# A change to a kernel

A Trainium2 kernel in Tile. Each change is traced through the code before it is run; then its result is given, and at the end why.

## The inputs

From the reference program:

~~~python
D_MODEL = 1024
BATCH = 1
SEQ = 512
DEPTH = 2
D_FF = 2816
EPS = 1e-6
N_EVEN = (DEPTH + 1) // 2
N_ODD = DEPTH // 2
GLA_HEADS = 4
GLA_VAL = D_MODEL // 2
GLA_DV = GLA_VAL // GLA_HEADS
GLA_DK = GLA_DV // 2
GLA_KEY = GLA_HEADS * GLA_DK
GLA_GATE_RANK = 16
GLA_TAU = 16.0
GLA_CHUNK = 64
POOL_WINDOWS = (2, 4, 8, 16)
POOL_GROUPS = 4
POOL_WIDTH = D_MODEL // 2
POOL_GDIM = POOL_WIDTH // POOL_GROUPS
IN0_WIDTH = 2 * GLA_KEY + 2 * GLA_VAL + GLA_GATE_RANK + POOL_WIDTH
NSA_HDIM = 64
NSA_HEADS = D_MODEL // NSA_HDIM
NSA_KV_GROUPS = 2
NSA_HPG = NSA_HEADS // NSA_KV_GROUPS
NSA_KV = NSA_KV_GROUPS * NSA_HDIM
CMP_BLOCK = 32
CMP_STRIDE = 16
CMP_HIDDEN = 256
SLC_BLOCK = 64
SLC_TOP = 16
WINDOW = 512
Q_BLOCK = 128
IN1_WIDTH = NSA_HEADS * NSA_HDIM + 6 * NSA_KV + 3 * NSA_HEADS
NEG = -1e30
FORCE = 1e4
kernel_name = "hybrid_gla_pool_nsa_macaron"
_first_inputs = setup_inputs
~~~

The reference program's inputs, by name, type and shape:

~~~text
x: float32 [1, 512, 1024]
norm_ffn1: float32 [2, 1024]
ffn1_wg: float32 [2, 1024, 2816]
ffn1_wu: float32 [2, 1024, 2816]
ffn1_wd: float32 [2, 2816, 1024]
norm_mix: float32 [2, 1024]
norm_ffn2: float32 [2, 1024]
ffn2_wg: float32 [2, 1024, 2816]
ffn2_wu: float32 [2, 1024, 2816]
ffn2_wd: float32 [2, 2816, 1024]
a_w_in: float32 [1, 1024, 2064]
a_gate_w2: float32 [1, 16, 256]
a_gate_b: float32 [1, 256]
a_gla_norm: float32 [1, 128]
a_pool_w: float32 [1, 4, 128, 128]
a_pool_scale: float32 [1, 512]
a_w_out: float32 [1, 1024, 1024]
c_w_in: float32 [1, 1024, 1840]
c_cmp_pe: float32 [1, 32, 64]
c_cmpk_w1: float32 [1, 2048, 256]
c_cmpk_w2: float32 [1, 256, 64]
c_cmpv_w1: float32 [1, 2048, 256]
c_cmpv_w2: float32 [1, 256, 64]
c_w_out: float32 [1, 1024, 1024]
final_norm: float32 [1024]
~~~

## The kernel

This version passes the check below. Parts that the changes do not touch are left out, as marked.

~~~python
from contextlib import ExitStack
import concourse.bass as bass
import concourse.tile as tile
from concourse import mybir
F32 = mybir.dt.float32
F32R = mybir.dt.float32r
BF = mybir.dt.bfloat16
U32 = mybir.dt.uint32
AF = mybir.ActivationFunctionType
OP = mybir.AluOpType
AX = mybir.AxisListType
PSUM = bass.MemoryType.PSUM
T = 512
D = 1024
F = 2816
KB = D // 128
FB = F // 128
PARTS = (8, 7, 7)
EPS = 1e-6
C_GATEB, C_GLAN, C_POOLS, C_VANY, C_ROWM, C_PE, C_W2, C_RC = 56, 58, 59, 63, 64, 66, 82, 338
N_VEC = 402
NRAW = 3
VPART = (0, 3, 6, 8)
def unit_shapes():
    out = []
    def ffn(j):
        f0 = 0
        for p, n in enumerate(PARTS):
            for f in range(f0, f0 + n):
                out.append((("g", j, f), 1024, True))
                out.append((("u", j, f), 1024, True))
            for d in range(KB):
                out.append((("d", j, p, d), n * 128, True))
            f0 += n
    ffn(0)
    out.append((("gr",), 128, True))
    for nm in ("k0", "k1", "q0", "q1"):
        out.append(((nm,), 1024, True))
    for i in range(4):
        out.append((("v", i), 1024, True))
    for i in (3, 2, 1, 0):
        out.append((("p", i), 1024, True))
    for i in range(4):
        out.append((("gg", i), 1024, True))
    for d in range(KB):
        out.append((("ao", d), 1024, True))
    ffn(1)
    ffn(2)
    for nm in ("kc", "vc"):
        out.append(((nm,), 1024, True))
    out.append((("ks",), 1024, True))
    for nx in (("w1", 0, 0), ("w1", 0, 1), ("kw",), ("w1", 0, 2), ("w1", 0, 3), ("qq", 0), ("w1", 1, 0), ("w1", 1, 1),
               ("vsw", 0), ("w1", 1, 2), ("w1", 1, 3), ("vsw", 1), ("vsw", 2)):
        n = 304 * (VPART[nx[1] + 1] - VPART[nx[1]]) if nx[0] == "vsw" else 1024
        out.append((nx, n, nx[0] != "w1"))
    for m in range(1, KB):
        out.append((("qq", m), 1024, True))
    for d in range(KB):
        out.append((("co", d), 1024, True))
    ffn(3)
    return out
def build(tc, a, stages=None):
    nc = tc.nc
    ctx = ExitStack()
    with ctx:
        _build(ctx, tc, nc, a, stages)
def _build(ctx, tc, nc, a, stages):
    if stages is None:
        stages = ("f0", "m0", "f1", "f2", "m1", "f3", "fin")
    pool = lambda name, bufs=1, **kw: tc.tile_pool(name=name, bufs=bufs, **kw)
    cst = ctx.enter_context(pool("cst"))
    res = ctx.enter_context(pool("res"))
    xp = ctx.enter_context(pool("xp", 8))
    wp = ctx.enter_context(pool("wp", 3))
    npl = ctx.enter_context(pool("npl", 1))
    ctx.enter_context(tc.manual_schedule())
    V, S, P, TE = nc.vector, nc.scalar, nc.gpsimd, nc.tensor
    f32 = lambda ap: ap.bitcast(F32)
    h = []
    for k in range(KB):
        t = res.tile([128, T], F32, name=f"h{k}")
        h.append(t)
    vec = cst.tile([128, N_VEC], F32, name="vec")
    ident = cst.tile([128, 128], F32, name="ident")
    ones = cst.tile([128, 128], F32, name="ones")
    mhalf = cst.tile([128, 4], F32, name="mhalf")
    V.memset(ones, 1.0)
    zero = cst.tile([128, 64], F32, name="zero")
    V.memset(zero, 0.0)
    V.memset(mhalf, -0.5)
    ones_r = cst.tile([128, 128], F32R, name="ones_r")
    V.tensor_copy(ones_r, ones)
    warm = cst.tile([1, 1], F32, name="warm")
    S.activation(warm, ones[0:1, 0:1], AF.Silu)
    units = [u for u in unit_shapes()]
    def used(key):
        if key[0] in ("g", "u", "d"):
            return f"f{key[1]}" in stages
        if key[0] in ("kc", "vc", "ks", "kw", "vsw", "w1", "qq", "co"):
            return "m1" in stages
        return "m0" in stages
    offs, off = [], 0
    for key, n, sp in units:
        offs.append(off)
        off += 128 * n
    sel = [i for i, (key, n, sp) in enumerate(units) if used(key)]
    class Stream:
        def __init__(self):
            self.i = self.nd = self.ncv = 0
            self.pool_lo = False
            self.raw, self.hi, self.lo = {}, {}, {}
        def dma_parts(self, parts):
            key, n, sp = units[sel[0]]
            t = wp.tile([128, 1024], F32, name="wr", bufs=NRAW)
            src = bass.AP(tensor=a["wts"].tensor, offset=a["wts"].offset + offs[sel[0]], ap=[[n, 128], [1, n]])
            self.raw[0] = t
            self.nd = 1
            for c in range(parts):
                c = slice(n * c // parts, n * (c + 1) // parts)
                nc.sync.dma_start(t[:, c], src[:, c])
                yield
        def dma(self, upto):
            while self.nd < min(upto, len(sel)):
                j = self.nd
                if j >= NRAW:
                    o = j - NRAW
                    if o >= (self.ncv if units[sel[o]][2] else self.i):
                        return
                key, n, sp = units[sel[j]]
                t = wp.tile([128, 1024], F32, name="wr", bufs=NRAW)
                src = bass.AP(tensor=a["wts"].tensor, offset=a["wts"].offset + offs[sel[j]],
                              ap=[[n, 128], [1, n]])
# ... lines 133 to 135 left out
        def half(self, c0, w=512):
# ... lines 137 to 142 left out
            if sp and c0 < n:
                if c0 == 0:
                    self.hi[j] = wp.tile([128, 1024], F32R, name="wh")
                    self.lo[j] = wp.tile([128, 1024], F32R, name="wl")
                hi, lo, c = self.hi[j], self.lo[j], slice(c0, min(c0 + w, n))
                if key[0] == "gr":
                    q = hi[:, 0:384].rearrange("p (a b) -> p a b", b=48)
# ... lines 150 to 159 left out
        def conv(self, upto):
            while self.ncv < min(upto, len(sel)):
                self.half(0)
                self.half(512)
        def next(self, *key):
            j = self.i
            assert units[sel[j]][0] == key, (units[sel[j]][0], key)
            self.i += 1
            self.dma(j + 1)
            self.conv(j + 1)
            return self.hi.pop(j, None), self.lo.pop(j, None), self.raw.pop(j)
        def pump(self, ahead=2):
            self.dma(self.i + ahead)
            self.conv(self.i + ahead)
            self.dma(self.i + 5)
    W = Stream()
    class Norm:
        def __init__(self, gi):
            self.gi = gi
            self.xh, self.xl = [None] * KB, [None] * KB
            self.ssum = npl.tile([128, T], F32, name="ssum")
            self.n = 0
        def split(self, k):
            g = vec[:, self.gi * 8 + k:self.gi * 8 + k + 1]
            xh = xp.tile([128, T], F32R, name="xh")
            xl = xp.tile([128, T], F32R, name="xl")
            S.activation(xh, h[k], AF.Copy, scale=g)
            V.scalar_tensor_tensor(xl, h[k], g, f32(xh), op0=OP.mult, op1=OP.subtract)
            self.xh[k], self.xl[k] = xh, xl
        def square(self, k, eng=P):
            if self.n == 0:
                S.activation(self.ssum, h[k], AF.Square)
            else:
                sq = npl.tile([128, T], F32, name="sq", bufs=2)
                S.activation(sq, h[k], AF.Square)
                eng.tensor_tensor(self.ssum, self.ssum, sq, op=OP.add)
            self.n += 1
        def add(self, k):
            self.split(k)
            self.square(k)
        def add_final(self, k, c):
            g = vec[:, self.gi * 8 + k:self.gi * 8 + k + 1]
            if k < KB - 1:
                self.square(k)
                S.activation(h[k], h[k], AF.Copy, scale=g)
                return
            if c.start == 0:
                self.last = npl.tile([128, T], F32, name="sq", bufs=2)
                self.hg = npl.tile([128, T], F32, name="rstd")
            S.activation(self.last[:, c], h[k][:, c], AF.Square)
            if c.stop == T:
                V.tensor_scalar(self.hg, h[k], g, None, op0=OP.mult)
        def finish1(self, ps):
            self.rcol = rms_cols(self.ssum, 1.0 / D, ps)
            self.dg = rms_diag(self.rcol)
        def finish2(self, ps):
            self.rstd = rms_rows(self.dg, ps, npl, "rstd", 1)
            return self.rstd
    def rms_cols(ssum, scale, ps):
        for i in range(4):
            TE.matmul(ps[:, i:i + 1], ssum[:, i * 128:(i + 1) * 128], ones[:, 0:1], start=True, stop=True)
        var = npl.tile([128, 4], F32, name="var", bufs=2)
        V.tensor_scalar(var, ps[:, 0:4], scale, EPS, op0=OP.mult, op1=OP.add)
        rc = npl.tile([128, 4], F32, name="rc", bufs=2)
        P.tensor_tensor(rc, var, mhalf, op=OP.pow)
        return rc
    def rms_diag(rc):
        hi = npl.tile([128, T], F32R, name="dgh")
        lo = npl.tile([128, T], F32R, name="dgl")
        dg = npl.tile([128, T], F32, name="sq", bufs=2)
        for i in range(4):
            V.tensor_scalar(dg[:, i * 128:(i + 1) * 128], ident, rc[:, i:i + 1], None, op0=OP.mult)
        S.activation(hi, dg, AF.Copy)
        V.tensor_sub(lo, dg, f32(hi))
        return hi, lo
    def rms_rows(dg, ps, pool_, name, bufs):
        TE.matmul(ps, ones_r, dg[0], start=True, stop=False)
        TE.matmul(ps, ones_r, dg[1], start=False, stop=True)
        t = pool_.tile([128, T], F32, name=name, bufs=bufs)
        S.activation(t, ps, AF.Copy)
        return t
    def mm3(out, wh, wl, xh, xl, first, last):
        TE.matmul(out, wh, xh, start=first, stop=False)
        TE.matmul(out, wh, xl, start=False, stop=False)
        TE.matmul(out, wl, xh, start=False, stop=last)
    def proj(out, w, nm, ncol=128, mid=None):
        hi, lo, _ = w
        for k in range(KB):
            if k == 6 and mid:
                mid()
            mm3(out, hi[:, k * ncol:(k + 1) * ncol], lo[:, k * ncol:(k + 1) * ncol],
                nm.xh[k], nm.xl[k], k == 0, k == KB - 1)
    def ffn(j, nm, nxt, split=True, first=False):
        with ExitStack() as c:
# ... lines 254 to 257 left out
            for p, n in enumerate(PARTS):
                ah, al = [], []
                wait = []
                def gate(pg):
                    t1 = wk.tile([128, T], F32, name="t1")
                    V.tensor_mul(t1, pg, nm.rstd)
                    sg = wk.tile([128, T], F32, name="sg")
                    S.activation(sg, t1, AF.Silu)
                    return sg
                def act(pu, sg):
                    t2 = wk.tile([128, T], F32, name="t2")
                    V.tensor_mul(t2, pu, nm.rstd)
                    av = wk.tile([128, T], F32, name="av")
                    V.tensor_mul(av, sg, t2)
                    ahi = ap_.tile([128, T], F32R, name="ahi")
                    alo = ap_.tile([128, T], F32R, name="alo")
                    S.activation(ahi, av, AF.Copy)
                    V.tensor_sub(alo, av, f32(ahi))
                    ah.append(ahi)
                    al.append(alo)
                def norm(step):
                    pn = ps.tile([128, T], F32, name="pn", bufs=1)
                    if step:
                        nm.finish2(pn)
                    else:
                        nm.finish1(pn)
                f1 = 1 if first else 0
                for f in range(f0, f0 + n):
                    pg = ps.tile([128, T], F32, name="pg")
                    proj(pg, W.next("g", j, f), nm)
                    if f == f1:
                        norm(0)
                    W.pump()
                    sg = gate(pg) if f > f1 else None
                    pu = ps.tile([128, T], F32, name="pu")
                    proj(pu, W.next("u", j, f), nm, mid=(lambda: norm(1)) if f == f1 else None)
                    wait.append((pg, pu, sg))
                    if f < f1:
                        W.pump()
                        for k in range(4, KB):
                            nm.square(k, V)
                        continue
                    for n_, (g_, u_, s_) in enumerate(wait):
                        s_ = s_ or gate(g_)
                        if n_ == 0:
                            W.pump()
                        act(u_, s_)
                    wait = []
                f0 += n
                for d in range(KB):
                    pd = ps.tile([128, T], F32, name="pd")
# ... lines 309 to 313 left out
                    for c in ((slice(0, 256), slice(256, T)) if fin and d == KB - 1 else (slice(0, T),)):
                        V.scalar_tensor_tensor(h[d][:, c], pd[:, c], 0.5, h[d][:, c], op0=OP.mult, op1=OP.add)
                        if fin:
                            nxt.add_final(d, c)
                    if p == len(PARTS) - 1 and split:
                        nxt.add(d)
                    W.pump()
    def mixer0(nm, nxt):
        with ExitStack() as c:
# ... lines 323 to 326 left out
            cmask = sb.tile([128, 128], F32, name="cmask")
            nc.sync.dma_start(cmask, a["gmask"])
            gw2 = sb.tile([48, 256], F32, name="gw2")
            nc.sync.dma_start(gw2, a["gw2"])
            one_c = sb.tile([128, 1], F32, name="one_c")
            V.memset(one_c, 1.0)
            smask = se.tile([128, T], F32, name="smask")
# ... lines 334 to 336 left out
            for i in range(4):
                t = sb.tile([128, T], F32, name=f"attT{i}")
                P.memset(t, 0.0)
                attT.append(t)
            def pj():
                return ps.tile([128, T], F32, name="pj", bufs=2)
            def at():
                return ps.tile([128, T], F32, name="at", bufs=2)
            pgr = ps.tile([128, T], F32, name="po", bufs=3)
            ghl = W.next("gr")[0]
            for k in range(KB):
                TE.matmul(pgr[0:48, :], ghl[:, k * 48:(k + 1) * 48], nm.xh[k], start=k == 0, stop=False,
                          skip_group_check=True)
                TE.matmul(pgr[0:16, :], ghl[:, k * 48:k * 48 + 16], nm.xl[k], start=False, stop=k == KB - 1,
                          skip_group_check=True)
            W.pump()
            nm.finish1(at())
            pk0 = pj()
# ... lines 355 to 357 left out
            grT = se.tile([48, T], F32, name="grT")
            V.tensor_mul(grT, pgr[0:48, :], rstd[0:48, :])
            kT, qT = [], []
            def evac(name, p, scale=None):
                t = se.tile([128, T], F32, name=name)
                if scale is None:
                    V.tensor_mul(t, p, rstd)
                else:
                    V.scalar_tensor_tensor(t, p, scale, rstd, op0=OP.mult, op1=OP.mult)
                return t
            kT.append(evac("kT0", pk0))
            W.pump()
            pk1 = pj()
            proj(pk1, W.next("k1"), nm)
            kT.append(evac("kT1", pk1))
            W.pump()
            bT, eb, enb, kend, qdec, kinv, dec = [], [], [], [], [], [], []
            zz = []
            for b in range(2):
                pz = at()
                TE.matmul(pz, gw2[:, b * 128:(b + 1) * 128], grT, start=True, stop=True)
                z = sb.tile([128, T], F32, name="w", bufs=5)
                S.activation(z, pz, AF.Identity, bias=vec[:, C_GATEB + b:C_GATEB + b + 1])
                na = sb.tile([128, T], F32, name="w", bufs=5)
                V.scalar_tensor_tensor(na, z, -1.0, z, op0=OP.mult, op1=OP.min)
                S.activation(na, na, AF.Exp)
                zz.append((z, na))
            for b in range(2):
                z, na = zz[b]
                S.activation(na, na, AF.Ln, bias=one_c[:, 0:1])
                V.scalar_tensor_tensor(z, z, 0.0, na, op0=OP.min, op1=OP.subtract)
                bt = se.tile([128, T], F32, name=f"bT{b}")
                V.tensor_tensor_scan(bt, smask, z, 0.0, op0=OP.mult, op1=OP.add)
# ... lines 391 to 393 left out
            qT.append(evac("qT0", pq0, 0.125))
            W.pump()
            pq1 = pj()
            proj(pq1, W.next("q1"), nm)
            qT.append(evac("qT1", pq1, 0.125))
            W.pump()
            for b in range(2):
                e = sb.tile([128, T], F32, name="w", bufs=5)
                S.activation(e, bT[b], AF.Exp, scale=1.0 / 16)
                qd = sb.tile([128, T], F32, name=f"qd{b}")
                V.tensor_mul(qd, qT[b], e)
                e2 = sb.tile([128, T], F32, name="w", bufs=5)
                S.activation(e2, bT[b], AF.Exp, scale=-1.0 / 16)
                ki = sb.tile([128, T], F32, name=f"ki{b}")
                V.tensor_mul(ki, kT[b], e2)
                bv = bT[b].rearrange("p (c t) -> p c t", t=64)
                df = sb.tile([128, T], F32, name="w", bufs=5)
# ... lines 411 to 413 left out
                ke = se.tile([128, T], F32, name=f"ke{b}")
                V.tensor_mul(ke, kT[b], df)
                dc = sb.tile([128, 8], F32, name=f"dc{b}")
# ... lines 417 to 421 left out
            def att(hd):
                b, r = divmod(hd, 2)
                p = at()
                for tb in range(4):
                    s = slice(tb * 128, (tb + 1) * 128)
                    TE.matmul(p[:, s], kinv[b][r * 64:(r + 1) * 64, s], qdec[b][r * 64:(r + 1) * 64, s],
                              start=True, stop=True)
                V.copy_predicated(attT[hd].rearrange("p (c t) -> p c t", t=128),
                                  cmask.bitcast(U32)[:, None, :].to_broadcast([128, 4, 128]),
                                  p.rearrange("p (c t) -> p c t", t=128))
            vt = []
            pv = [ps.tile([128, T], F32, name="po", bufs=3) for _ in range(3)] + [pj()]
            for i in range(4):
                hi, lo, _ = W.next("v", i)
                for tb in range(4):
                    for kk in range(2):
                        k = 2 * i + kk
                        ts = slice(tb * 128, (tb + 1) * 128)
                        cs = slice(kk * 512, (kk + 1) * 512)
                        mm3(pv[tb], nm.xh[k][:, ts], nm.xl[k][:, ts], hi[:, cs], lo[:, cs], k == 0, k == KB - 1)
                W.pump()
                if i in (1, 2):
                    att(2 * i - 2)
                    att(2 * i - 1)
            for tb in range(4):
                t = sb.tile([128, T], F32, name=f"vt{tb}")
# ... lines 448 to 450 left out
            def kend_t():
                for b in range(2):
                    p = at()
                    for tb in range(4):
                        TE.transpose(p[:, tb * 128:(tb + 1) * 128], kend[b][:, tb * 128:(tb + 1) * 128], ident)
                    t = sb.tile([128, T], F32, name=f"kt{b}")
                    S.activation(t, p, AF.Copy)
                    ketok.append(t)
# ... lines 459 to 461 left out
            pwr = sb.tile([128, 512], F32, name="w", bufs=5)
            nc.sync.dma_start(pwr, a["poolw"])
            pwh = sl.tile([128, 512], F32R, name="pwh")
            pwl = sl.tile([128, 512], F32R, name="pwl")
# ... lines 466 to 468 left out
            for i in range(2):
                t = sl.tile([128, 16 + T], F32, name=f"pp{i}")
                P.memset(t[:, :16], 0.0)
                pp.append(t)
            wsum = [sl.tile([128, 16 + T], F32, name=f"wsum{i}") for i in range(4)]
# ... lines 474 to 476 left out
            def gproj(i):
                p = pj()
                proj(p, W.next("gg", i), nm)
                t = sb.tile([128, T], F32, name="w", bufs=5)
                V.tensor_mul(t, p, rstd)
                sg[i] = sl.tile([128, T], F32, name="sg", bufs=2)
                S.activation(sg[i], t, AF.Silu)
                W.pump()
            mh, ml = [None] * KB, [None] * KB
            win = {}
            def pproj(i):
                p = pj()
                proj(p, W.next("p", i), nm)
                x = pp[i % 2]
                V.tensor_mul(x[:, 16:], p, rstd)
                src, step = x, 1
                for q in range(i + 1):
                    dst = wsum[2 + i % 2] if q == i else wsum[q % 2]
                    P.tensor_tensor(dst[:, 16:], src[:, 16:], src[:, 16 - step:16 - step + T], op=OP.add)
                    src, step = dst, step * 2
                win[i] = (x, src)
                W.pump()
            def pmean(i):
                x, src = win[i]
                t = sb.tile([128, T], F32, name="w", bufs=5)
                V.scalar_tensor_tensor(t, src[:, 16:], 1.0 / (2 << i), x[:, 16:], op0=OP.mult, op1=OP.subtract)
                t2 = sb.tile([128, 16], F32, name="pd2", bufs=2)
                V.tensor_mul(t2, src[:, 16:32], vec[:, C_RC + 16 * i:C_RC + 16 * i + 16])
                V.tensor_sub(t[:, :16], t2, x[:, 16:32])
                ph = sl.tile([128, T], F32R, name="ph")
                pl = sl.tile([128, T], F32R, name="pl")
                S.activation(ph, t, AF.Copy)
                V.tensor_sub(pl, t, f32(ph))
                win[i] = (ph, pl)
            def pmat(i):
                ph, pl = win[i]
                hi, lo = pwh, pwl
                po = pj()
                mm3(po, hi[:, i * 128:(i + 1) * 128], lo[:, i * 128:(i + 1) * 128], ph, pl, True, True)
                sc = vec[:, C_POOLS + i:C_POOLS + i + 1]
                mh[4 + i] = sl.tile([128, T], F32R, name=f"mh{4 + i}")
                ml[4 + i] = sl.tile([128, T], F32R, name=f"ml{4 + i}")
                S.activation(mh[4 + i], po, AF.Copy, scale=sc)
                V.scalar_tensor_tensor(ml[4 + i], po, sc, f32(mh[4 + i]), op0=OP.mult, op1=OP.subtract)
            st = []
            def states(b):
                s = sb.tile([128, 7, 128], F32, name=f"S{b}")
# ... lines 524 to 540 left out
            def o_head(hd):
                b, r = divmod(hd, 2)
                p = ps.tile([128, T], F32, name="po", bufs=3)
# ... lines 544 to 551 left out
                sq = sl.tile([128, T], F32, name="osq")
                S.activation(sq, p, AF.Square)
                og[hd] = (p, sq)
            def o_sum(hd):
                og[hd] += (rms_cols(og[hd][1], 1.0 / 128, at()),)
            def o_diag(hd):
                og[hd] += (rms_diag(og[hd][2]),)
            def o_norm(hd):
                r_ = rms_rows(og[hd][3], ps.tile([128, T], F32, name="pn", bufs=1), sb, "w", 5)
                V.tensor_mul(attT[hd], og[hd][0], r_)
            def o_gate(*hds):
                for hd in hds:
                    t = attT[hd]
                    V.scalar_tensor_tensor(t, t, vec[:, C_GLAN:C_GLAN + 1], sg[hd], op0=OP.mult, op1=OP.mult)
                    mh[hd] = sl.tile([128, T], F32R, name=f"mh{hd}")
                    ml[hd] = sl.tile([128, T], F32R, name=f"ml{hd}")
                    S.activation(mh[hd], t, AF.Copy)
                for hd in hds:
                    V.tensor_sub(ml[hd], attT[hd], f32(mh[hd]))
# ... lines 571 to 607 left out
            def out(d, pd, w, ks_):
                hi, lo, _ = w
                for k in ks_:
                    mm3(pd, hi[:, k * 128:(k + 1) * 128], lo[:, k * 128:(k + 1) * 128], mh[k], ml[k], k == 7, k == 3)
            pds = [(pj(), W.next("ao", 0))]
            out(0, *pds[0], (7, 6, 5, 4, 0, 1, 2))
            W.pump()
            pds.append((pj(), W.next("ao", 1)))
            out(1, *pds[1], (7, 6, 5, 4, 0, 1, 2))
            for d in range(KB):
# ... lines 618 to 623 left out
                V.tensor_add(h[d], pd, h[d])
                nxt.add(d)
                if d:
                    W.pump()
    def mixer1(nm, nxt):
        with ExitStack() as c:
# ... lines 630 to 632 left out
            gts = sb.tile([128, 4, 16, 3], F32, name="gts")
            identb = sb.tile([128, 128], BF, name="identb")
            V.tensor_copy(identb, ident)
            negb = sb.tile([128, 128], BF, name="negb")
            VSa = sb.tile([128, 4, 4, 192], F32R, name="VS")
            S.activation(VSa[:, :, :, 128:192].rearrange("p a b c -> p (a b) c"),
                         zero[:, None, :].to_broadcast([128, 16, 64]), AF.Copy)
            V3a = sb.tile([128, 4, 128], F32, name="V3")
            P.memset(V3a[:, :, 64:128], 0.0)
            for br in range(2):
                for g in range(2):
                    kA[br, g] = sb.tile([128, T], F32R, name=f"kA{br}{g}")
                    kB[br, g] = sb.tile([68, T], F32R, name=f"kB{br}{g}")
                    P.dma_start(kB[br, g][64:68, :], a["keyrows"])
                    VS[br, g], V3[br, g] = VSa[:, 2 * br + g], V3a[:, 2 * br + g]
            for g in range(2):
                KC[g] = sb.tile([128, 2, 32], F32, name=f"KC{g}")
                P.memset(KC[g], 0.0)
                for hh in range(2):
                    VC[g, hh] = sb.tile([128, 128], F32R, name=f"VC{g}{hh}")
            op_ = c.enter_context(pool("m1o", 1, reuse_waits="tile"))
            o = [op_.tile([128, T], F32, name=f"o{m}") for m in range(KB)]
            aq = c.enter_context(pool("m1u", 1, reuse_waits="tile"))
            qst, bias, qp = {}, {}, {}
            def qload(m):
                t = aq.tile([128, 4, 2, 32], F32, name="cb", bufs=2)
                nc.sync.dma_start(t, a["cbias"][m])
                bias[m] = t
                qb = []
                for hh in range(2):
                    b_ = aq.tile([128, T], F32R, name="qB", bufs=4)
                    P.dma_start(b_[64:68, :], a["qrows"][2 * m + hh])
                    qb.append(b_)
                qst[m] = [None, None, qb]
            def qproj(m, k, bank=None):
                if k == 0:
                    qp[m] = (bank or ps.tile([128, T], F32, name="X"), W.next("qq", m))
                p, (hi, lo, _) = qp[m]
                mm3(p, hi[:, k * 128:(k + 1) * 128], lo[:, k * 128:(k + 1) * 128], nm.xh[k], nm.xl[k],
                    k == 0, k == KB - 1)
            def qevac(m, step):
                if step == 0:
                    qf = aq.tile([128, T], F32, name="qf", bufs=2)
# ... lines 676 to 680 left out
                if step == 0:
                    qst[m][1].append(aq.tile([128, T], F32R, name="qA", bufs=3))
# ... lines 683 to 692 left out
            def values(tb, part, bank=None):
                if part == 0:
                    pvs[tb] = bank or ps.tile([128, T], F32, name="O", bufs=2)
                p = pvs[tb]
                hi, lo, _ = vsw[part]
                for k in range(VPART[part], VPART[part + 1]):
                    c = slice((k - VPART[part]) * 304, (k - VPART[part] + 1) * 304)
                    xh, xl = nm.xh[k][:, tb * 128:(tb + 1) * 128], nm.xl[k][:, tb * 128:(tb + 1) * 128]
                    mm3(p[:, 0:304], xh, xl, hi[:, c], lo[:, c], k == 0, k == KB - 1)
            def values_out(tb):
                p, rc = pvs.pop(tb), rcol[:, tb:tb + 1]
                src = p[:, 0:256].rearrange("p (a b) -> p a b", b=64)
                S.activation(VSa[:, :, tb, 64:128], src, AF.Copy, scale=rc)
                S.activation(gts[:, tb].rearrange("p b c -> p (b c)"), p[:, 256:304], AF.Tanh,
                             scale=rhalf[:, tb:tb + 1])
                if tb == 3:
                    S.activation(V3a[:, :, 0:64], src, AF.Copy, scale=rc)
                V.scalar_tensor_tensor(VSa[:, :, tb, 0:64], src, rc, f32(VSa[:, :, tb, 64:128]),
                                       op0=OP.mult, op1=OP.subtract)
            with ExitStack() as c2:
                s2 = c2.enter_context(pool("m1t", 1, reuse_waits="tile"))
                ps = c2.enter_context(pool("m1p", 2, space=PSUM, reuse_waits="tile"))
                neg = s2.tile([128, 128], F32, name="neg")
                nc.sync.dma_start(neg, a["neg"])
                R, Z = {}, {}
                def pj():
                    return ps.tile([128, T], F32, name="pj", bufs=4)
                def pn():
                    return ps.tile([128, T], F32, name="pn", bufs=2)
                def relay(nmx, p):
                    r = s2.tile([128, 2, 32, 8], F32, name="R" + nmx)
                    for par in range(2):
                        for g in range(2):
                            view = lambda x: x[g * 64:(g + 1) * 64, :].rearrange(
                                "p (n r two) -> p n r two", r=8, two=2)[:, :, :, par]
                            V.tensor_mul(r[par * 64:(par + 1) * 64, g], view(p), view(rstd))
                    R[nmx] = r
                def windows(nmx):
                    z = s2.tile([128, 16, 2, 31], F32, name="Z" + nmx)
                    for s in range(2):
                        V.tensor_add(z[:, 8 * s:8 * s + 8],
                                     R[nmx][:, :, s:s + 31, :].rearrange("p g n r -> p r g n"),
                                     vec[:, C_PE + 8 * s:C_PE + 8 * s + 8][:, :, None, None]
                                     .to_broadcast([128, 8, 2, 31]))
                    Z[nmx] = z
# ... lines 738 to 740 left out
                nm.finish1(pn0)
                W.pump()
                pvc = pj()
                proj(pvc, W.next("vc"), nm)
                rstd = nm.finish2(pn())
                rcol = nm.rcol
                rhalf = s2.tile([128, 4], F32, name="rhalf")
# ... lines 748 to 750 left out
                V.tensor_copy(negb, neg)
                W.pump()
                relay("v", pvc)
                windows("v")
                def keys(br, key):
                    p = pj()
                    proj(p, W.next(key), nm)
                    W.pump(3)
                    kf = s2.tile([128, T], F32, name="kf", bufs=2)
                    V.tensor_mul(kf, p, rstd)
                    k2 = s2.tile([64, T], F32, name="k2", bufs=2)
# ... lines 762 to 768 left out
                def hidden(wi, nmx, i0):
                    if i0 == 0:
                        hbank[wi] = pn()
                    ph = hbank[wi]
                    for i in range(i0, i0 + 2):
                        _, _, raw = W.next("w1", wi, i)
                        for q in range(4):
                            kt = 4 * i + q
                            TE.matmul(ph[0:62, 0:256], Z[nmx][:, kt].rearrange("p a b -> p (a b)"),
                                      raw[:, q * 256:(q + 1) * 256], start=kt == 0, stop=kt == 15)
                        W.pump()
                def gelu(wi):
                    ph = hbank[wi]
                    x = s2.tile([62, 256], F32, name="gx", bufs=2)
                    V.tensor_copy(x, ph[0:62, 0:256])
                    u = aq.tile([62, 256], F32, name="gu", bufs=2)
                    V.tensor_mul(u, x, x)
                    V.tensor_scalar(u, u, 0.044715, 1.0, op0=OP.mult, op1=OP.add)
                    V.tensor_mul(u, u, x)
                    S.activation(u, u, AF.Tanh, scale=0.7978845608028654)
                    V.tensor_scalar(u, u, 1.0, 0.5, op0=OP.add, op1=OP.mult)
                    V.tensor_mul(u, u, x)
                    hid.append(u)
# ... lines 792 to 797 left out
                for k in range(KB):
                    qproj(0, k, bank)
                W.pump()
                gelu(0)
                for e in range(4):
# ... lines 803 to 805 left out
                for part in range(3):
# ... lines 807 to 814 left out
                    if part < 2:
                        W.pump()
                    if part == 0:
                        hidden(1, "v", 2)
# ... lines 819 to 823 left out
                warm = s2.tile([1, 1], F32, name="warm")
                S.activation(warm, zero[0:1, 0:1], AF.Exp)
            hk = aq.tile([128, 2, 64], F32, name="hk")
            hv = aq.tile([128, 2, 2, 4, 32], F32, name="hv")
            P.memset(hv, 0.0)
            def cmp_weights(i):
                pk = ps.tile([128, T], F32, name="T", bufs=2)
# ... lines 831 to 867 left out
            OFF = (0, 128, 384, 768)
            JX = ((0, 1), (2,), (3,))
            Pt, St, Sb, PT, ob = {}, {}, {}, {}, {}
            def scores(u, x):
# ... lines 872 to 874 left out
                bk = ps.tile([128, T], F32, name="S", bufs=3)
                def half(w, keys, start, stop):
                    for j in JX[x]:
                        c0 = 256 if j == 1 else 0
                        n = max(256, 128 * (j + 1))
                        TE.matmul(bk[:, c0:c0 + n], w[:, j * 128:(j + 1) * 128], keys[:, 0:n],
                                  start=start and j != 1, stop=stop, skip_group_check=True)
                        Sb[u, j] = bk[:, c0:c0 + (j + 1) * 128]
                half(qa, kA[br, g], True, False)
                if x == 0:
                    d_ = bk.rearrange("p (a b) -> p a b", b=128)[:, 0:4:3, :]
                    TE.matmul(d_, identb, negb[:, None, :].to_broadcast([128, 2, 128]), start=False, stop=False,
                              skip_group_check=True)
                else:
                    j = JX[x][0]
                    TE.matmul(bk[:, j * 128:(j + 1) * 128], identb, negb, start=False, stop=False,
                              skip_group_check=True)
                half(qb[0:68, :], kB[br, g], False, True)
            def rowmax(u, x):
                if x == 0:
                    St[u] = at_.tile([128, 16], F32, name="st", bufs=3)
                    Pt[u] = at_.tile([128, 1280], F32, name="P", bufs=3)
                for j in JX[x]:
                    V.tensor_reduce(St[u][:, j:j + 1], Sb[u, j], axis=AX.X, op=OP.max, negate=True)
            def exps(u, x):
                st = St[u]
                for j in JX[x]:
                    S.activation(Pt[u][:, OFF[j]:OFF[j] + 128 * (j + 1)], Sb.pop((u, j)), AF.Exp,
                                 bias=st[:, j:j + 1], accum_out=st[:, 4 + j:5 + j])
            def weigh(u):
                m, hh, br = u
                st, pt = St.pop(u), Pt[u]
                V.reciprocal(st[:, 8:12], st[:, 4:8])
                V.tensor_mul(st[:, 12:16], st[:, 8:12], gts[:, :, 2 * m + hh, 1 + br])
                for j in range(4):
                    x = pt[:, OFF[j]:OFF[j] + 128 * (j + 1)]
                    P.tensor_scalar(x, x, st[:, 12 + j:13 + j], 1.0, op0=OP.mult, op1=OP.mult)
            KX = ((0,), (1, 3), (2,))
            def transposes(u, x):
                pt = Pt[u]
                bk = ps.tile([128, T], F32, name="T", bufs=2)
                c0 = 0
                for kb in KX[x]:
                    for j in range(kb, 4):
                        TE.transpose(bk[:, c0:c0 + 128], pt[:, OFF[j] + kb * 128:OFF[j] + (kb + 1) * 128], ident)
                        c0 += 128
                PT[u, x] = bk
                if x == 2:
                    del Pt[u]
            def his(u, x):
                bk = PT[u, x]
                n = (512, 384, 256)[x]
                hi = at_.tile([128, n], F32R, name=f"PTh{x}")
                lo = at_.tile([128, n], F32R, name=f"PTl{x}")
                S.activation(hi, bk[:, 0:n], AF.Copy)
                p3 = None
                if x == 1:
                    p3 = at_.tile([128, 128], F32, name="PT3")
                    S.activation(p3, bk[:, 384:512], AF.Copy)
                PT[u, x] = (hi, lo, p3, bk[:, 0:n])
            def lows(u, x):
                hi, lo, _, src = PT[u, x]
                V.tensor_sub(lo, src, f32(hi))
            def pv(u, x):
                m, hh, br = u
                g = m // 4
                hi, lo, p3, _ = PT.pop((u, x))
                if br == 0 and x == 0:
                    ob[m, hh] = ps.tile([128, T], F32, name="O", bufs=2)
                bk = ob[m, hh]
                vs = VS[br, g]
                kb = (0, 1, 2)[x]
                q0 = kb * 128
                TE.matmul(bk[:, q0:512], vs[:, kb, 0:128], hi, start=(br == 0 and kb == 0), stop=False,
                          skip_group_check=True)
                TE.matmul(bk[:, q0:512], vs[:, kb, 64:192], lo, start=False, stop=False, skip_group_check=True)
                if x == 1:
                    TE.matmul(bk[:, 384:512], V3[br, g], p3, start=False, stop=False, skip_group_check=True)
            cm = {}
            def cmp_step(m, step):
                if step == 0:
                    p = ps.tile([128, T], F32, name="S", bufs=3)
                    for j in range(4):
                        TE.matmul(p[:, j * 64:(j + 1) * 64], qst[m][0][:, j * 128:(j + 1) * 128],
                                  KC[m // 4].rearrange("p a b -> p (a b)"), start=True, stop=True)
                    e = at_.tile([128, 8, 32], F32, name="ce", bufs=2)
                    st = at_.tile([128, 3, 8], F32, name="cst", bufs=2)
                    cm[m] = (e, st)
                    V.tensor_add(e, p[:, 0:256].rearrange("p (a b) -> p a b", b=32),
                                 bias[m].rearrange("p a h b -> p (a h) b"))
                elif step == 1:
                    e, st = cm[m]
                    V.tensor_reduce(st[:, 0], e, axis=AX.X, op=OP.max)
                    V.tensor_sub(e, e, st[:, 0][:, :, None].to_broadcast([128, 8, 32]))
                    S.activation(e, e, AF.Exp)
                elif step == 2:
                    e, st = cm[m]
                    V.tensor_reduce(st[:, 1], e, axis=AX.X, op=OP.add)
                    V.reciprocal(st[:, 2], st[:, 1])
                    V.tensor_mul(st[:, 1].rearrange("p (a b) -> p a b", b=2),
                                 st[:, 2].rearrange("p (a b) -> p a b", b=2), gts[:, :, 2 * m:2 * m + 2, 0])
                    P.tensor_tensor(e, e, st[:, 1][:, :, None].to_broadcast([128, 8, 32]), op=OP.mult)
                elif step == 3:
                    e, st = cm[m]
                    p = ps.tile([128, T], F32, name="S", bufs=3)
                    for j in range(4):
                        TE.transpose(p[0:64, j * 128:(j + 1) * 128],
                                     e[:, 2 * j:2 * j + 2].rearrange("p a b -> p (a b)"), ident)
                    cm[m] = p
                else:
                    p = cm[m]
                    t = at_.tile([128, T], F32R, name="PC")
                    S.activation(t[0:64, :], p[0:64, :], AF.Copy)
                    V.tensor_sub(t[64:128, :], p[0:64, :], f32(t[0:64, :]))
                    cm[m] = t
            oq = {}
            def out_head(m, hh, step):
                bk = ob[m, hh]
                if step == 0:
                    TE.matmul(bk, VC[m // 4, hh], cm[m], start=False, stop=True, skip_group_check=True)
                elif step == 1:
                    oq[m, hh] = at_.tile([64, T], F32, name="ox")
                    S.activation(oq[m, hh], bk[64:128, :], AF.Copy)
                else:
                    V.tensor_add(o[m][hh * 64:(hh + 1) * 64, :], bk[0:64, :], oq[m, hh])
            U = [(m, hh, br) for m in range(KB) for hh in range(2) for br in range(2)]
            NU = len(U)
            W.pool_lo = True
            at_t = lambda t: (U[t // 3], t % 3) if 0 <= t < 3 * NU else None
            QEV = ({8: 0, 9: 1, 10: 2, 12: 3, 14: 4, 16: 6, 17: 5}, {11: 0, 12: 1, 13: 2, 14: 3, 16: 4, 17: 6, 18: 5})
            CMP = {5: 0, 6: 1, 8: 2, 11: 3, 12: 4}
            oh, ol, pds = {}, {}, {}
            def osplit(m, pool_, tags):
                oh[m], ol[m] = (pool_.tile([128, T], F32R, name=n_, bufs=b_) for n_, b_ in tags)
                S.activation(oh[m], o[m], AF.Copy)
                V.tensor_sub(ol[m], o[m], f32(oh[m]))
            def oproj(d, k0, k1):
                if d not in pds:
                    pds[d] = (ps.tile([128, T], F32, name="T" if d > 2 else "S" if d else "X",
                                      bufs=2 if d > 2 else 3 if d else 1), W.next("co", d))
                pd, (hi, lo, _) = pds[d]
                for k in range(k0, k1):
                    mm3(pd, hi[:, k * 128:(k + 1) * 128], lo[:, k * 128:(k + 1) * 128], oh[k], ol[k],
                        k == 0, k == KB - 1)
            FILL = [(78 + 3 * m, osplit, m, xp, (("xh", 8), ("xl", 8))) for m in range(4)]
            FILL += [(92, osplit, 4, aq, (("qA", 3), ("qB", 4))), (95, osplit, 5, aq, (("qA", 3), ("qB", 4))),
                     (98, osplit, 6, aq, (("qA", 3), ("qB", 4)))]
            FILL += [(80, W.half, 0), (83, W.half, 512), (86, W.half, 0), (89, W.half, 512)]
            FILL += [(88 + 2 * k, oproj, 0, k, k + 1) for k in range(4)]
            FILL += [(97 + k, oproj, 0, 4 + k, 5 + k) for k in range(3)]
            FILL += [(97 + k, oproj, 1, 2 * k, 2 * k + 2) for k in range(3)] + [(100, oproj, 1, 6, 7)]
            FILL += [(101 + k, oproj, 2, 2 * k, 2 * k + 2) for k in range(3)] + [(104, oproj, 2, 6, 7)]
            for t in range(-3, 3 * NU + 11):
                m1, k2 = divmod(t + 3, 12)
                m1 += 1
                if at_t(t):
                    scores(*at_t(t))
                if m1 < KB:
                    kq = k2 - 3 if m1 == 1 else k2
                    if 0 <= kq < 8:
                        qproj(m1, kq)
                    if k2 == 4:
                        qload(m1)
                if at_t(t - 6):
                    transposes(*at_t(t - 6))
                if at_t(t - 7):
                    his(*at_t(t - 7))
                if at_t(t - 1):
                    u, x = at_t(t - 1)
                    rowmax(u, x)
                    exps(u, x)
                if at_t(t - 7):
                    lows(*at_t(t - 7))
                if 1 <= t <= 5:
                    cmp_weights(t - 3)
                if at_t(t - 8):
                    u, x = at_t(t - 8)
                    pv(u, x)
                for lag in range(3):
                    if at_t(t - 8 - lag):
                        u, x = at_t(t - 8 - lag)
                        if x == 2 and u[2] == 1:
                            out_head(u[0], u[1], lag)
                for d in (0, 1):
                    if 1 <= m1 - d < KB and k2 + 12 * d in QEV[m1 - d == 1]:
                        qevac(m1 - d, QEV[m1 - d == 1][k2 + 12 * d])
                m, k3 = divmod(t, 12)
                for d in (0, 1):
                    if 0 <= m - d < KB and k3 + 12 * d in CMP:
                        cmp_step(m - d, CMP[k3 + 12 * d])
                if at_t(t - 1) and at_t(t - 1)[1] == 2:
                    weigh(at_t(t - 1)[0])
                for st_ in range(len(FILL)):
                    if FILL[st_][0] == t:
                        FILL[st_][1](*FILL[st_][2:])
                if 0 <= m < KB - 1:
                    if k3 == (4 if m else 6):
                        W.dma(W.i + 2)
                        W.half(0)
                    if k3 == (7 if m else 8):
                        W.half(512)
                        W.dma(W.i + 5)
            W.pool_lo = False
            att_.close()
            sp = c.enter_context(pool("m1x", 1, reuse_waits="tile"))
            osplit(KB - 1, sp, (("oh", 1), ("ol", 1)))
            for d in range(KB):
                oproj(d, 0 if d > 2 else KB - 1, KB)
                V.tensor_add(h[d], pds.pop(d)[0], h[d])
                if d < 4:
                    nxt.split(d)
                nxt.square(d)
                W.pump(min(d + 1, 2))
            for d in range(4, KB):
                nxt.split(d)
    gains = {"f0": 0, "f1": 4, "m0": 2, "m1": 3, "f2": 1, "f3": 5, "fin": 6}
    nc.sync.dma_start(vec[:, 0:56], a["vec"][:, 0:56])
    first = W.dma_parts(4)
    for k in range(KB):
        nc.sync.dma_start(h[k], a["xt"][k])
        if k % 2 == 0:
            next(first, None)
    next(first, None)
    nc.gpsimd.dma_start(ident, a["ident"])
    nc.gpsimd.dma_start(vec[:, 56:N_VEC], a["vec"][:, 56:N_VEC])
    W.dma(3)
    nm = Norm(gains[stages[0]])
    for k in range(KB):
        if stages[0] != "fin":
            nm.split(k)
        if k % 2 == 0:
            W.half(128 * k, 256)
    W.pump()
    for k in range(4 if stages[0][0] == "f" else KB):
        nm.square(k, V)
    for i, s in enumerate(stages):
        if s == "fin":
            with ExitStack() as c:
                ps = c.enter_context(pool("zp", 8, space=PSUM, reuse_waits="tile"))
                ob_ = c.enter_context(pool("zo", 1, reuse_waits="tile"))
                bank = [ps.tile([128, T], F32, name="o") for _ in range(8)]
                bank[1], bank[6] = bank[6], bank[1]
                p = bank[7]
                def sums(x, first):
                    for tb in range(4):
                        TE.matmul(p[:, tb:tb + 1], x[:, tb * 128:(tb + 1) * 128], ones[:, 0:1],
                                  start=first and tb == 0, stop=not first, skip_group_check=True)
                def trans(k, tbs=range(4)):
                    for tb in tbs:
                        c0 = k % 4 * 128
                        TE.transpose(bank[tb + k // 4 * 4][:, c0:c0 + 128], h[k][:, tb * 128:(tb + 1) * 128], ident)
                sums(nm.ssum, True)
                h[KB - 1] = nm.hg
                trans(0)
                trans(1)
                sums(nm.last, False)
                for k in range(2, 4):
                    trans(k)
                var = npl.tile([128, 4], F32, name="var", bufs=2)
                V.tensor_scalar(var, p[:, 0:4], 1.0 / D, EPS, op0=OP.mult, op1=OP.add)
                rc = npl.tile([128, 4], F32, name="rc", bufs=2)
                P.tensor_tensor(rc, var, mhalf, op=OP.pow)
                for k in range(4, KB):
                    trans(k, range(3))
                for k in range(4, KB):
                    trans(k, range(3, 4))
                for n in range(8):
                    t = ob_.tile([128, T], F32, name=f"ot{n}")
                    for c0, c1 in ((0, 256), (256, T)) if n == 0 else ((0, T),):
                        if n % 2:
                            V.tensor_scalar(t[:, c0:c1], bank[n][:, c0:c1], rc[:, n % 4:n % 4 + 1], None, op0=OP.mult)
                        else:
                            S.activation(t[:, c0:c1], bank[n][:, c0:c1], AF.Copy, scale=rc[:, n % 4:n % 4 + 1])
                        (nc.scalar if n % 2 else nc.sync).dma_start(
                            a["out"][n % 4 * 128:(n % 4 + 1) * 128, n // 4 * 512 + c0:n // 4 * 512 + c1], t[:, c0:c1])
            break
        last = i == len(stages) - 1
        nxt = Norm(gains[stages[i + 1]] if not last else 0)
        sp = last or stages[i + 1] != "fin"
        if s[0] == "f":
            ffn(int(s[1]), nm, nxt, sp, i == 0)
        elif s == "m0":
            mixer0(nm, nxt)
        else:
            mixer1(nm, nxt)
        nm = nxt
        if last:
            out = a["out"].rearrange("(k a) d -> k (a d)", k=KB).rearrange("k (p t) -> k p t", t=T)
            for k in range(KB):
                nc.sync.dma_start(out[k], h[k])
def layout(i):
    import numpy as np
    A = lambda n: np.asarray(i[n])
    feat = lambda w: w.reshape(8, 128, -1).transpose(1, 0, 2).reshape(128, -1)
    gu = {}
    parts = []
    win, cin = A("a_w_in")[0], A("c_w_in")[0]
    ffw = [(A(f"ffn{1 + (j % 2)}_wg")[j // 2], A(f"ffn{1 + (j % 2)}_wu")[j // 2], A(f"ffn{1 + (j % 2)}_wd")[j // 2])
           for j in range(4)]
    fs = [sum(PARTS[:p]) for p in range(len(PARTS))]
    wout, cout = A("a_w_out")[0], A("c_w_out")[0]
    w1 = [A("c_cmpk_w1")[0], A("c_cmpv_w1")[0]]
    for key, n, sp in unit_shapes():
        t = key[0]
        if t in ("g", "u"):
            w = ffw[key[1]][0 if t == "g" else 1]
            b = feat(w[:, key[2] * 128:(key[2] + 1) * 128])
        elif t == "d":
            _, j, p, d = key
            w = ffw[j][2][fs[p] * 128:(fs[p] + PARTS[p]) * 128, d * 128:(d + 1) * 128]
            b = w.reshape(PARTS[p], 128, 128).transpose(1, 0, 2).reshape(128, -1)
        elif t == "gr":
            b = feat(win[:, 1536:1552])
        elif t in ("q0", "q1", "k0", "k1"):
            c0 = (256 if t[0] == "k" else 0) + 128 * int(t[1])
            b = feat(win[:, c0:c0 + 128])
        elif t == "v":
            b = feat(win[:, 512:1024])[:, key[1] * 1024:(key[1] + 1) * 1024]
        elif t == "gg":
            b = feat(win[:, 1024 + 128 * key[1]:1152 + 128 * key[1]])
        elif t == "p":
            c0 = 1552 + 128 * key[1]
            b = feat(win[:, c0:c0 + 128])
        elif t == "ao":
# ... lines 1199 to 1233 left out
    def split(v):
        b = v.astype(f).view(np.uint32)
        hi = (b & np.uint32(0xFFFFF000)).view(f)
        return hi, v.astype(f) - hi
# ... lines 1238 to 1256 left out
def kernel(**inputs):
# ... lines 1258 to 1262 left out
    for name, v in layout(inputs).items():
        v = np.ascontiguousarray(v)
        arrays[f"in_{name}_dram"] = v
        args[name] = nc.dram_tensor(f"in_{name}_dram", v.shape, mybir.dt.from_np(v.dtype), kind="ExternalInput").ap()
    args["out"] = nc.dram_tensor("out_0_dram", (T, D), F32, kind="ExternalOutput").ap()
# ... lines 1268 to 1273 left out
~~~

## The check

Each version is built for the chip and then run in the instruction-level simulator with its race detector on. The run must end, and the outputs must be finite and agree with the reference within bounds. A version can fail by a data race, a semaphore race, a deadlock, NaN or inf, wrong values, a read of memory that it has not written, or a refusal by the build. The simulator fills memory that was never written with NaN and refuses most reads of bytes that still belong to an earlier tile. Tile gives a tile its slot at its first write; tiles of one tag take their slots in the order in which the code first writes them, while other ready work may be reordered; a deadlock over slots is found when the kernel is built.

## Change 1, to the kernel above

~~~diff
--- before.py
+++ after.py
@@ -21,6 +21,13 @@
 N_VEC = 402
 NRAW = 3
 VPART = (0, 3, 6, 8)
+OS = (84, 86, 87, 89, 90, 92, 97)
+HV = ((93, 0), (95, 512), (98, 0), (100, 512))
+OP_ = [(96, (0, 0, 2)), (97, (0, 2, 4)), (98, (0, 4, 6)), (99, (0, 6, 7)), (100, (1, 0, 2)), (101, (1, 2, 4)), (102, (1, 4, 6)), (103, (1, 6, 7))]
+ND = {}
+for _t, (_d, _a, _b) in OP_:
+    ND[_d] = _b
+NS = 8
 def unit_shapes():
     out = []
     def ffn(j):
@@ -1016,14 +1023,11 @@
                 for k in range(k0, k1):
                     mm3(pd, hi[:, k * 128:(k + 1) * 128], lo[:, k * 128:(k + 1) * 128], oh[k], ol[k],
                         k == 0, k == KB - 1)
-            FILL = [(78 + 3 * m, osplit, m, xp, (("xh", 8), ("xl", 8))) for m in range(4)]
-            FILL += [(92, osplit, 4, aq, (("qA", 3), ("qB", 4))), (95, osplit, 5, aq, (("qA", 3), ("qB", 4))),
-                     (98, osplit, 6, aq, (("qA", 3), ("qB", 4)))]
-            FILL += [(80, W.half, 0), (83, W.half, 512), (86, W.half, 0), (89, W.half, 512)]
-            FILL += [(88 + 2 * k, oproj, 0, k, k + 1) for k in range(4)]
-            FILL += [(97 + k, oproj, 0, 4 + k, 5 + k) for k in range(3)]
-            FILL += [(97 + k, oproj, 1, 2 * k, 2 * k + 2) for k in range(3)] + [(100, oproj, 1, 6, 7)]
-            FILL += [(101 + k, oproj, 2, 2 * k, 2 * k + 2) for k in range(3)] + [(104, oproj, 2, 6, 7)]
+            X_ = (xp, (("xh", 8), ("xl", 8)))
+            Q_ = (aq, (("qA", 3), ("qB", 4)))
+            FILL = [(t_, osplit, m, *(X_ if m < 4 else Q_)) for m, t_ in enumerate(OS)]
+            FILL += [(t_, W.half, c_) for t_, c_ in HV]
+            FILL += [(t_, oproj, *x_) for t_, x_ in OP_]
             for t in range(-3, 3 * NU + 11):
                 m1, k2 = divmod(t + 3, 12)
                 m1 += 1
@@ -1079,13 +1083,13 @@
             sp = c.enter_context(pool("m1x", 1, reuse_waits="tile"))
             osplit(KB - 1, sp, (("oh", 1), ("ol", 1)))
             for d in range(KB):
-                oproj(d, 0 if d > 2 else KB - 1, KB)
+                oproj(d, ND.get(d, 0), KB)
                 V.tensor_add(h[d], pds.pop(d)[0], h[d])
-                if d < 4:
+                nxt.square(d)
+                if d < NS:
                     nxt.split(d)
-                nxt.square(d)
                 W.pump(min(d + 1, 2))
-            for d in range(4, KB):
+            for d in range(NS, KB):
                 nxt.split(d)
     gains = {"f0": 0, "f1": 4, "m0": 2, "m1": 3, "f2": 1, "f3": 5, "fin": 6}
     nc.sync.dma_start(vec[:, 0:56], a["vec"][:, 0:56])
~~~

### Trace

1. The hunks, in order.
 - Hunk 1 adds module constants: OS (osplit times), HV (W.half times), OP_ (oproj times), ND (k already done per d) and NS = 8.
 - Hunk 2 rebuilds FILL. It touches xp tags xh/xl, aq tags qA/qB, wp tags wh/wl and PSUM tags X, S and T.
 - Hunk 3 starts the tail oproj at ND.get(d, 0), puts nxt.square before nxt.split, and runs split inside the loop for all d < 8. The post-loop range(8, 8) is empty.

2. ND. The loop overwrites ND[_d] with `_b`: d=0 gives 2, 4, 6, 7 and d=1 gives 2, 4, 6, 7. So ND = {0: 7, 1: 7}. The tail runs k=7 for d=0 and d=1, and k=0..7 for d=2..7. Each bank gets its start at k==0 and its stop at k==7 exactly once. d=2 is now done wholly in the tail, so no k is lost or doubled.

3. Is o[m] complete at its osplit? Unit (m,1,1) has index 4m+3, so its x=2 sits at t = 12m+11. The lag-2 out_head comes when t-10 reaches it, at t = 12m+21.
 - m=4: 69, against split 90.
 - m=5: 81, against 92.
 - m=6: 93, against 97.
 - m=0: 21, against 84.
 m=7 is complete at t=105, and the loop runs to 3*32+10 = 106; its split follows the loop. Every osplit reads finished data.

4. Is each oh[k] written before oproj reads it? (96, k 0–1) follows 84 and 86. (97, k 2–3) follows 87 and 89. (98, k 4–5) follows 90 and 92. (99, k=6) follows 97. The d=1 entries at 100..103 come later still. Names and times agree.

5. Weight units. The in-loop halves for m=0..6 convert one unit per m. The pair for m=6 falls at t=76 and t=79. With qq1 converted before the loop, these cover qq2..qq7 and then co0. HV converts co1 at 93/95 and co2 at 98/100. oproj(0) calls next at 96 and oproj(1) at 100, both after their halves. wh has 3 slots under wp's default: co0, co1, and co2 in the slot of qq7. The reads of qq7 end with qproj(7,7): m1=7 starts at t=69, so k2=7 is t=76. Parts of dma and half are left out. The assert order of keys co 0, 1, 2 holds.

6. qA (3 slots) and qB (4 slots). Parts of qevac are left out; the printed line appends one qA tile per head. The scores of unit (6,1,·) end at t=83, those of (7,0,·) at 89, and those of (7,1,·) at 95. osplit(4) at 90 can use the slot of (6,1), osplit(5) at 92 that of (7,0), and osplit(6) at 97 that of (7,1). qB has two slots free from m=6 and a third after 89. The new times 90, 92 and 97 all fall after the needed reads, so this question closes.

7. xh/xl at the first osplits. xp has 8 slots per tag, holding nm.xh[0..7] until qproj(7,7) at t=76. osplit(0) at 84 is later. After osplit(3), oh[0..3] hold four xh slots, and four are free.

8. PSUM in the tail. d=0 is in X. d=1 and d=2 are in S, bufs 3. d=3..7 are in T, bufs 2: banks a, b, a, b, a. So oproj(5) needs pds[3] consumed, oproj(6) needs pds[4] consumed, and oproj(7) needs `V.tensor_add(h[5], pds.pop(5)[0], h[5])` done. That alone is ordinary pipelining.

9. The new splits. nxt.split(d) makes `xh = xp.tile(...)` and `xl = xp.tile(...)`. For d=0..3 these take the four free slots. The new tiles stay live, since the following ffn(3) reads them through nm.xh[k]. At d=4 the xh tag holds oh[0], oh[1], oh[2], oh[3], nxt.xh[0..3]: 8 of 8. The ninth tile needs one of oh[0..3]. Who still reads those? `oproj(d, ND.get(d, 0), KB)` for d=5, 6, 7 starts at k=0 and reads oh[0..3] and ol[0..3] each time. So no slot of this tag can be released before the matmuls of oproj(7).

10. Does oproj(7) depend on split(4)? The build is under `tc.manual_schedule()`, and the code orders its queues by hand. Even the stream's dma method returns when the old tile's readers have not yet been issued (`if o >= (self.ncv if units[sel[o]][2] else self.i): return`). With code order kept, VectorE's queue holds: tensor_add h[4], split(4)'s scalar_tensor_tensor into xl, then tensor_add h[5]. By the Trainium skill's PSUM page the ScalarE, VectorE and GpSimdE queues are strict FIFO, so h[5]'s add stands behind split(4). Following the ring:
 - split(4) waits for the release of an xh and an xl slot, which needs oproj(7).
 - oproj(7) waits for T bank a, held by pds[5].
 - pds[5] waits for the h[5] add, which is behind split(4) on VectorE.
 The ring closes. ScalarE adds a second hold, because split(4)'s activation precedes square(5) and the later work.

11. Could free reordering save it? Only if the scheduler moved split(4) past the add of h[5], toward the removed placement `for d in range(4, KB)` after the loop. The tags xh and T are different, so the rule of order within one tag does not forbid that move. The manual schedule is what speaks against it; its exact behaviour is not printed, so some doubt remains. The removed bound `if d < 4` matched exactly the four free xh slots.

12. square before split. square writes ssum or sq from h[d], and split reads h[d]. Neither writes h, so the values are unchanged. The swap does not alter step 9.

13. Weighing. Steps 2–8 and 12 close with correct values and lifetimes. Steps 9 and 10 leave a slot demand at d=4 that only later instructions can satisfy, and those stand behind it on VectorE. Under an in-order schedule this is certain and is found at build time as a deadlock over slots, before any value is computed. The forecast is a deadlock; the remaining chance of a pass is that the scheduler reorders around it.

Verdict before the run: it deadlocks (chance of passing: 10 in 100).

### Result

The version deadlocked.

~~~text
DeadlockException: Deadlock detected!
Tile wr_12729 (needed by I-12730, InstDMACopy from kernel.py::140) is waiting for a slot of tag 'wr' (without tag= or offset=, a tile's tag is its name) of pool 'wp' (bufs=3); all of that tag's slots are held by wr_12606, wr_12647, wr_12688.
Tile xh_12719 (needed by I-12721, InstActivation from kernel.py::193) is waiting for a slot of tag 'xh' (without tag= or offset=, a tile's tag is its name) of pool 'xp' (bufs=8); all of that tag's slots are held by xh_12125, xh_12173, xh_12204, xh_12254, xh_12581, xh_12596, xh_12637, xh_12678.
If the tiles on a line above must be live at the same time, raise bufs= for their tag or give some of them another tag.
  line 1272, in kernel: with tile.TileContext(nc) as tc:
~~~

## Trying a fix

Steps 9 and 10 found this: xh_12719 is the ninth `xh`, `split(4)`; the eight holders are `oh[0..3]` and `nxt.xh[0..3]`. wr_12729 is secondary: its slot needs the conversion of wr_12606, queued behind that split. `NS = 8` is the fault; four slots are free.

~~~diff
--- before.py
+++ after.py
@@ -28,5 +28,5 @@
 for _t, (_d, _a, _b) in OP_:
     ND[_d] = _b
-NS = 8
+NS = 4
 def unit_shapes():
     out = []
~~~

With `NS = 4` the loop takes only the four free xh and xl slots. The splits for d = 4 to 7 follow the last `oproj`, so every reader of `oh[0..3]` stands before them and the ring is gone. The new times, `ND` and square before split stay. The remaining risk is a fault in the new FILL times that the deadlock hid, such as wrong values or a race; steps 2 to 8 found none. Chance of passing: 92 in 100.

The patched version passed the check.

The pass confirms that `NS = 4` removes the stall; it does not prove each new FILL time alone, and the patched version was not run on a chip. The patch cures the fault and adds no extra order. It gives up only splits 4 to 7 inside the loop. Separate tags for those tiles would be another place, if SBUF space allows. Tying wr_12606 to that queue leans on the left-out lines of `half`.

## Why change 1 failed

By the printed code and the message, a slot cannot serve an instruction when its holder still has a reader to come and that reader in turn needs work queued behind the instruction in manual order. Before the change, `if d < 4:` protected these lines: it took only the four free slots and left splits 4 to 7 until after oproj(7), when oh[0..3] had no reader left.

On a chip. The build stops while the instructions are being ordered, so no program exists and nothing reaches a chip.

The trace in hindsight. Step 9 decided it, with its count of eight holders and their readers. One detail of step 1 is false: the FILL entries run oproj only for d=0 and d=1 (before the change also d=2), so hunk 2 touches X and S but not T, which oproj first uses in the tail. That does not affect the verdict. Step 10 closed the ring through the T bank and the h[5] add, which by the code exists. The trace did not follow the weight path at d=4, where the pump converts co 6 behind split(4), likely on a queue that the split blocks, so the stall also shows at `wr`. Step 11's doubt is settled: the scheduler did not move the splits past the adds. Steps 5 and 6 leaned on the left-out parts of half, dma and qevac. The patched version keeps the new FILL times and the tail start values of step 2, and it passed.

To carry over. When a manually ordered loop starts allocating new tiles earlier, count the tag's live slots at each trip and check whether any old holder that must give up its slot still has a reader to come which itself depends on work queued behind the new allocation, such as the evacuation of a PSUM bank or a weight conversion. A later reader that in no way depends on that work, directly or through others (for its inputs, for the slot it writes, or through anything it must follow, such as what stands ahead of it in its own engine's manual order), and is not itself queued behind the new allocation, only makes the allocation wait.
